# A change to a kernel

A Trainium2 kernel in raw Bass for eight cores. Each change is traced through the code before it is run; then its result is given, and at the end why.

## The inputs

From the reference program:

~~~python
D_MODEL = 1024
BATCH = 4
SEQ = 8192
DEPTH = 1
N_MEM = 256
HEAD_DIM = 64
N_ATTN_HEADS = 8
N_MEM_HEADS = 4
POOL_WINDOWS = (2, 4, 8, 16)
N_POOL_GROUPS = 4
POOL_GROUP_DIM = 64
D_ATTN = N_ATTN_HEADS * HEAD_DIM
D_POOL = N_POOL_GROUPS * POOL_GROUP_DIM
D_XMEM = N_MEM_HEADS * HEAD_DIM
D_MIX = D_ATTN + D_POOL + D_XMEM
D_IN = 3 * D_ATTN + D_POOL + D_XMEM
DILATED = ((128, 1), (512, 4), (2048, 16))
BLK = 128
D_FF = 4 * D_MODEL
EPS = 1e-6
kernel_name = 'hymba_dilated_pool_memory_layer'
def setup_inputs(seed: int = 0) -> dict:
    key = jax.random.key(seed)
    ks = jax.random.split(key, 13)
    def nrm(k, shape, fan_in):
        return jax.random.normal(k, shape, jnp.float32) * (fan_in ** -0.5)
    def gain(k, shape):
        return 1.0 + 0.1 * jax.random.normal(k, shape, jnp.float32)
    return {
        'x': jax.random.normal(ks[0], (BATCH, SEQ, D_MODEL), jnp.float32),
        'mem': jax.random.normal(ks[1], (BATCH, N_MEM, D_MODEL), jnp.float32),
        'g_mix': gain(ks[2], (DEPTH, D_MODEL)),
        'w_in': nrm(ks[3], (DEPTH, D_MODEL, D_IN), D_MODEL),
        'g_mem': gain(ks[4], (DEPTH, D_MODEL)),
        'w_mem_kv': nrm(ks[5], (DEPTH, D_MODEL, 2 * D_XMEM), D_MODEL),
        'w_pool': nrm(ks[6], (DEPTH, N_POOL_GROUPS, POOL_GROUP_DIM, POOL_GROUP_DIM), POOL_GROUP_DIM),
        'pool_scale': gain(ks[7], (DEPTH, D_POOL)),
        'w_out': nrm(ks[8], (DEPTH, D_MIX, D_MODEL), D_MIX),
        'g_ffn': gain(ks[9], (DEPTH, D_MODEL)),
        'w_ff1': nrm(ks[10], (DEPTH, D_MODEL, D_FF), D_MODEL),
        'w_ff2': nrm(ks[11], (DEPTH, D_FF, D_MODEL), D_FF),
        'g_final': gain(ks[12], (D_MODEL,)),
    }
~~~

## The kernel

This version passes the check below. Parts that the changes do not touch are left out, as marked.

~~~python
import math
import numpy as np
from contextlib import ExitStack
import concourse.bass as bass
import concourse.mybir as mybir
from concourse.bass_utils import run_bass_kernel_spmd
F32 = mybir.dt.float32
BF16 = mybir.dt.bfloat16
AF = mybir.ActivationFunctionType
ALU = mybir.AluOpType
D = 1024
SEQ = 8192
NB = 4
TOK = 512
NHALO = 4
NOWN = 8
NT = NHALO + NOWN
LAST = NT - 1
EPS = 1e-6
NRING = 3
KSLOTS = 2
NPB = 4
NBATCH = 24
P_V, P_K, P_Q, P_UM = 0, 1, 2, 3
P_WOUT = 4
P_FF1 = 6
P_FF2 = 14
P_KVM = 22
NPIECES = 23
G_MIX, G_FFN, G_FIN, G_MEM = 0, 1, 2, 3
SLOT = {P_V: 0, P_UM: 1, P_K: 2}
PROJ = {"v": P_V, "k": P_K, "q": P_Q, "u": P_UM}
KORD = (6, 7, 4, 5, 0, 1, 2, 3)
PARTS = ((0, 256), (256, 384), (384, 512))
NRAW = 8
class Signal:
    def __init__(self, sem, known):
        self.sem, self.known = sem, known
        self.value, self.after, self.passed = 0, {}, {}
    def up(self, event, by=1):
        self.value += by
        self.after[event] = self.value
        return self.sem, by
    def wait_ge(self, engine, event):
        value = self.known[event] if self.known else 1
        if self.passed.get(str(engine.engine), 0) < value:
            self.passed[str(engine.engine)] = value
            engine.wait_ge(self.sem, value)
    def wait_last(self, engine):
        engine.wait_ge(self.sem, max(self.known.values()) if self.known else 1)
def xbuf(j):
    return (1, 0, 2, 1, 0, 1)[j] if j <= NHALO + 1 else (j + 1) % 2
def merged(groups, side):
    side = sorted(side, key=lambda t: t[0])
    out, p = [], 0
    for s, g in enumerate(groups):
        while p < len(side) and side[p][0] <= s:
            out += side[p][1]
            p += 1
        out += g
    for _, g in side[p:]:
        out += g
    return out
# ... lines 64 to 83 left out
PIECES = ring_pieces()
POOL_STEPS = {True: 14, False: 10}
def pos_square(kind, j, at, pitch):
    return [(at + pitch * k, [("sq", kind, j, k)]) for k in range(8)]
def pos_norm(kind, j, at, pitch):
    return [(at + pitch * k, [("norm", kind, j, k)]) for k in range(8)]
def ends_pair(i):
    return i in (1, 3) or (i >= 4 and (i - 4) % 5 == 4)
def out_chunk(i):
    return 6 + i // 2 if i < 4 else (i - 4) // 5
def pos_attention(j, pitch, at=0):
    out = []
    for i in range(0, NBATCH, 2):
        p0 = at + pitch * i
        out.append((p0, [("front", j, i), ("front", j, i + 1)]))
        out.append((p0 + 2, [("back", j, i, "pool")]))
        out.append((p0 + (4 if ends_pair(i) else 3), [("back", j, i + 1, "pool")]))
        out += [(p0 + 4, [("shiftk", j, out_chunk(b))]) for b in (i, i + 1) if ends_pair(b) and i >= 4 and j < LAST]
    return out
def issues(order):
    out, n = [], 3
    for step in order:
# ... lines 106 to 116 left out
def halo_order():
    o = []
    for k in range(8):
        o.append(("chunk", 0, k))
        if k % 2 == 1:
            o.append(("stir", k, (5, 5, 3, 0)[k // 2]))
    o.append(("xload", "sp", 3, "h"))
    for q in range(4):
        o += [("castw", P_K, q, "act"), ("ksweep", 0, q)]
    o += [("castw", P_V, 0, "act"), ("castw", P_V, 1, "dve"), ("castw", P_V, 2, "act"), ("stat", "mix", 0),
          ("castw", P_V, 3, "dve"), ("column", 0)]
    o += [("kout", 0, ol) for ol in range(4)] + [("vsweep", 0, q) for q in range(4)] + [("vrest", 0)]
    o += [("chunk", 1, k) for k in range(8)] + [("xload", "sp", 4, "h")]
    o += [("vout", 0, b) for b in (3, 0, 1, 2)] + [("hput", 0)] + [("ksweep", 1, q) for q in range(4)]
    o += [("stat", "mix", 1), ("column", 1)] + [("kout", 1, ol) for ol in range(4)]
    o += [("chunk", 2, k) for k in range(8)] + [("vsweep", 1, q) for q in range(4)] + [("vrest", 1)]
    o += [("chunk", 3, k) for k in range(2)] + [("vout", 1, b) for b in (3, 0, 1, 2)] + [("hput", 1)]
    o += [("ksweep", 2, q) for q in range(3)] + [("stat", "mix", 2), ("column", 2), ("loadum",), ("ksweep", 2, 3)]
    o += [("chunk", 3, k) for k in range(2, 8)] + [("kout", 2, ol) for ol in range(4)]
    o += [("vsweep", 2, q) for q in range(4)] + [("stat", "mix", 3)] + [("norm", "mix", 3, k) for k in range(8)]
    o += [("vrest", 2), ("loadmem",)]
    o += [("vout", 2, b) for b in (3, 0, 1, 2)] + [("hput", 2)] + [("ksweep", 3, q) for q in range(4)]
    o += [("sq", "mix", 4, k) for k in range(4)] + [("kout", 3, 0), ("kout", 3, 1)]
    o += [("sq", "mix", 4, k) for k in range(4, 8)] + [("kout", 3, 2), ("kout", 3, 3)]
    o += [("vsweep", 3, q) for q in range(4)] + [("stat", "mix", 4), ("margin",)]
    o += [("norm", "mix", 4, k) for k in range(8)] + [("vrest", 3), ("xload", "sp", 5, "h")]
    o += [("vout", 3, b) for b in range(4)] + [("vread", 3), ("hget",)]
    return o
def first_projections():
    j = NHALO
    groups = [[("usweep", q)] for q in range(4)] + [[("proj", j, "v", b, 2)] for b in range(4)]
    groups[-1] = groups[-1] + [("vread", j)]
    groups += [[("proj", j, n, ol, 2)] for n in "kq" for ol in range(4)] + [[("mem", n)] for n in range(4)]
    side = [(8, [("writeback",)])]
    side += pos_square("mem", 0, 0, 0.3) + [(5, [("stat", "mem", 0)])] + pos_norm("mem", 0, 5.2, 0.3)
    side += pos_square("mix", j + 1, 7, 0.5) + [(15, [("stat", "mix", j + 1)])] + pos_norm("mix", j + 1, 15.3, 0.5)
    side += [(5.5 + 0.6 * n, [("pool", j, n)]) for n in range(POOL_STEPS[True] + 1)] + [(16.5, [("maps", j)])]
    return merged(groups, side) + [("xload", "pool", j, "r"), ("xload", "pool", j + 2, "h")]
def first_attention():
# ... lines 156 to 158 left out
    for name, ol in (("k", 0), ("k", 1), ("q", 0), ("k", 2), ("q", 1), ("k", 3)):
        left += [(0, ("proj", j, name, ol, 0)), (9 + 5 * ol, ("proj", j, name, ol, 1))]
    o, used, fronts, kept = [], 0, 0, None
    def fill(n):
        while n and left and fronts >= left[0][0]:
            step = left.pop(0)[1]
            if step[2] == "k" and step[4] == 1:
                o.append(("shiftk", NHALO, step[3]))
            o.append(step)
            n -= 1
# ... lines 169 to 194 left out
    first, last = j == NHALO, j == LAST
# ... lines 196 to 219 left out
    def release():
        now = list(held)
        held.clear()
        held.extend(("rawsq",) + g[1:] for g in now if g[0] == "scale")
        return now
# ... lines 225 to 239 left out
    first, last = j == NHALO, j == LAST
# ... lines 241 to 272 left out
def full_order():
    o = halo_order() + first_projections() + first_attention()
    for j in range(NHALO, NT):
        o += mix_order(j) + ffn_order(j)
    return issues(o)
def mm_banks(order):
    out, n = {}, 0
    for step in order:
# ... lines 281 to 284 left out
        elif name in ("mem", "wout", "ff1", "ff2part"):
# ... lines 286 to 297 left out
def score_banks(order):
    out, n = {}, 0
    for step in order:
        if step[0] in ("front", "maps") or step[:2] == ("stat", "ffn") and step[2] > NHALO:
            out[step] = n % 2
            n += 1
    return out
# ... lines 305 to 309 left out
    for step in order:
# ... lines 311 to 322 left out
def piece_end(step):
    name = step[0]
    if name == "wout" and step[2] % 4 == 3 or name == "ff1" and step[2] % 4 == 3:
        return step
    if name == "ff2" and step[3] % 2 == 1 and step[4] == 1:
        return step[:4]
    if name == "proj" and step[4] and step[3] == 3:
        return step[:4]
    return None
def emit(nc, known):
    order = full_order()
    MM, SC, SQB = mm_banks(order), score_banks(order), square_buffers(order)
    PIECE = {}
    for n, (pi, j, _, _) in enumerate(PIECES[3:], 3):
        PIECE[pi, j] = n
    def din(name, shape, dtype=F32):
        return nc.dram_tensor(name, shape, dtype, kind="ExternalInput").ap()
    xh = din("xh", [NHALO + NOWN, 128, 8, TOK])
    xr = din("xr", [NOWN, 128, 8, TOK])
# ... lines 342 to 344 left out
    cE1 = din("cE1", [128, 8, 2, 128], BF16)
    cE4 = din("cE4", [128, 8, 2, 128], BF16)
    cM16 = din("cM16", [96, 3, 8, 32], BF16)
    cwpool = din("cwpool", [128, 2, 128])
    csm = din("csm", [128, 8])
    cpc = din("cpc", [128, 2, 16])
    outd = nc.dram_tensor("out", [NOWN, 128, 8, TOK], F32, kind="ExternalOutput").ap()
    sc = nc.dram_tensor("wscratch", [NPIECES, 128, 4096], BF16).ap()
    vs = nc.dram_tensor("vscratch", [3, TOK, 768], BF16).ap()
    vsh = nc.dram_tensor("hscratch", [NHALO - 1, TOK, 768], BF16).ap()
    signals = {}
    with ExitStack() as es:
        def sb(name, shape, dtype):
            return es.enter_context(nc.sbuf_tensor(name, shape, dtype))
        def psum(name, shape, dtype):
            return es.enter_context(nc.psum_tensor(name, shape, dtype))
        def signal(name):
            signals[name] = Signal(es.enter_context(nc.semaphore(name)), known.get(name))
            return signals[name]
        ring = [sb(f"ring{i}", [128, 4096], BF16) for i in range(NRING)]
        KT = sb("KT", [128, 4, KSLOTS * TOK], BF16)
        Vd1 = sb("Vd1", [128, 5, 4 * 192], BF16)
        Vd4 = sb("Vd4", [128, KSLOTS, 4, 4 * 192], BF16)
        K16 = sb("K16", [128, 4, 16, 3, 32], BF16)
        V16 = sb("V16", [128, 16, 4 * 192], BF16)
        Q = sb("Q", [128, 4, 16, 32], BF16)
        QM = sb("QM", [128, 2, TOK], BF16)
        U = sb("U", [128, 2, 16 + TOK], F32)
# ... lines 373 to 378 left out
        X = [sb(f"X{i}", [128, 8, TOK], F32) for i in range(2)]
# ... lines 380 to 405 left out
        half = [scb[i // 2][:, i % 2, :] for i in range(4)]
# ... lines 407 to 413 left out
        RAW = ["P0", "P1", "P2", "P3", "rt0", "rt1", "sq0", "sq1"]
        thirds = [sq[0][:].bitcast(BF16)[:, 0:TOK], sq[0][:].bitcast(BF16)[:, TOK:2 * TOK], sq[1][:].bitcast(BF16)[:, 0:TOK]]
        xq_in = [[signal(f"xq{i}_{h}") for h in range(4)] for i in range(2)]
        x_in = {(q, i, h): signal(f"x_{q}{i}_{h}") for q in ("sp", "pool") for i in range(3) for h in range(2)
                if q == "sp" or i < 2}
        staged_in = {P_K: [signal(f"stk{h}") for h in range(4)], P_V: [signal(f"stv{h}") for h in range(4)]}
        ring_in = [signal(f"ring_in{s}") for s in range(NRING)]
        ring_cast = [signal(f"ring_cast{s}") for s in range(NRING)]
        ring_back = [signal(f"ring_back{s}") for s in range(NRING)]
        q_in, q_back, kvm_in, mem_in = signal("q_in"), signal("q_back"), signal("kvm_in"), signal("mem_in")
        const_in, gc_in, csm_in, cpc_in = signal("const_in"), signal("gc_in"), signal("csm_in"), signal("cpc_in")
        col_in = [signal(f"col_in{i}") for i in range(2)]
        v_out = {q: [signal(f"v_out_{q}{b}") for b in range(4)] for q in ("sp", "pool")}
        v_in = {q: [signal(f"v_in_{q}{i}") for i in range(2)] for q in ("sp", "pool")}
        v16_in, hput_in = signal("v16_in"), [signal(f"hput{i}") for i in range(NHALO - 1)]
        stored = [[signal(f"stored{i}_{h}") for h in range(2)] for i in range(2)]
        last_io = [signal(f"last{k}") for k in range(8)]
        keyed, valued_h, summed_pe = signal("halo_keys"), signal("halo_values"), signal("norm_sums")
        margined, used_u = signal("halo_u"), signal("first_u")
        mm_done, scored, weighed, mapped = signal("mm_done"), signal("scored"), signal("weighed"), signal("mapped")
        gained_a, squared, rooted, copied_a = signal("gained_a"), signal("squared"), signal("rooted"), signal("copied_a")
        cast_a, exped, denom, relued = signal("cast_a"), signal("exped"), signal("denom"), signal("relued")
        raw_sq, split_a, y_pooled = signal("raw_sq"), signal("split_a"), signal("y_pooled")
        gained_v, summed, normed, copied_v = signal("gained_v"), signal("summed"), signal("normed"), signal("copied_v")
        cast_v, masked, numer, resid = signal("cast_v"), signal("masked"), signal("numer"), signal("resid")
        relu_sq, scaled, split_v, pooled = signal("relu_sq"), signal("scaled"), signal("split_v"), signal("pooled")
        set_v, v_copied, finished, y_last = signal("set_v"), signal("v_copied"), signal("finished"), signal("y_last")
        filled, y_mixed, shifted = signal("filled"), signal("y_mixed"), signal("shifted")
        pe, act, dve, pool, sp = nc.tensor, nc.scalar, nc.vector, nc.gpsimd, nc.sync
        queue = {"sp": sp, "pool": pool, "act": act}
        back_of = {P_V: (ring_back[0], P_V), P_UM: (ring_back[1], P_UM), P_K: (ring_back[2], P_K), P_Q: (q_back, P_Q)}
        back_of |= {pi: (ring_back[n % NRING], n) for n, (pi, _, _, back) in enumerate(PIECES) if back}
        def h_of(j):
            return h2T if j <= NHALO + 1 and j % 2 == 1 else hT
        def tokens(kind, j):
            return PARTS[j] if kind == "part" else (0, 256) if kind == "mem" else (0, TOK)
        def acc_of(kind, j):
            lo, hi = tokens(kind, j)
            if kind == "mem":
                return val[:, lo:hi]
            return (acc[j % 2] if kind == "mix" and j <= NHALO + 1 else acc[1] if kind in ("fin", "part") else acc[0])[:, lo:hi]
        def x_of(kind, j):
            lo, hi = tokens(kind, j)
            if kind == "mem":
                return memf
            return X[LAST % 2][:, :, lo:hi] if kind == "part" else X[xbuf(j)] if kind == "mix" else X[j % 2]
        def x_landed(engine, j, k):
            if j <= 1:
                xq_in[xbuf(j)][k // 2].wait_ge(engine, ("h", j))
            else:
                x_in["sp" if j <= NHALO + 1 else "pool", xbuf(j), k // 4].wait_ge(engine, ("h", j))
        def h_ready(j, k):
            if j < NHALO - 1:
                (gained_a if k % 2 == 0 else gained_v).wait_ge(pe, ("mix", j, k))
            else:
                normed.wait_ge(pe, ("mix", j, k))
        def landed(n):
            (ring_in if PIECES[n][2] else ring_cast)[n % NRING].wait_ge(pe, n)
        def slot_free(engine, n, ended):
            mm_done.wait_ge(engine, ended)
            old = PIECES[n - NRING][0]
            if n < 2 * NRING or PIECES[n - NRING][3]:
                back_of[old][0].wait_ge(engine, back_of[old][1])
        def has_terms(kind, j):
            return kind == "mix" and j > NHALO + 1 or kind == "ffn" and NHALO < j < LAST
# ... lines 479 to 508 left out
        def tensor_program():
            free = {}
            def take(*banks):
                for bank in banks:
                    for done, event in free.pop(bank, ()):
                        done.wait_ge(pe, event)
            def product(out, lhs, rhs, k, n):
                return pe.matmul(out, lhsT=lhs, rhs=rhs, start=k == 0, stop=k == n - 1)
            def halo_tokens(j, k, b):
                t = h_of(j)[:, k, :]
                return t.rearrange("p (a s) -> p a s", s=4)[:, :, b] if j < NHALO - 1 else t[:, b * 128:(b + 1) * 128]
            def halo_values(j, ks, bs):
# ... lines 521 to 523 left out
                for k in ks:
                    (cast_v if k // 2 % 2 else cast_a).wait_ge(pe, (P_V, k // 2))
                    h_ready(j, k)
                    for b in bs:
# ... lines 528 to 533 left out
            def a_ready(j, f):
                if j in (NHALO, LAST) and f < NRAW:
                    raw_sq.wait_ge(pe, (j, f))
                else:
                    relu_sq.wait_ge(pe, (j, f))
            for step in order:
# ... lines 540 to 545 left out
                elif name == "ksweep":
                    _, j, q = step
                    w = ring[SLOT[P_K]][:].rearrange("p (k c) -> p k c", k=8)
                    for k in (2 * q, 2 * q + 1):
                        cast_a.wait_ge(pe, (P_K, k // 2))
                        h_ready(j, k)
                        for ol in range(4):
# ... lines 553 to 651 left out
                elif name == "front":
# ... lines 653 to 655 left out
                    if i < 4:
                        copied_a.wait_ge(pe, ("mem", 3))
                        (copied_v if j == NHALO + 1 else copied_a).wait_ge(pe, ("u", j, 2 + i // 2))
                    else:
                        pr = (i - 4) // 5
                        (copied_v if j == NHALO + 1 else copied_a).wait_ge(pe, ("k", j, pr))
                        copied_a.wait_ge(pe, ("q", j, pr))
                        if i == 8 and j > NHALO:
                            shifted.wait_ge(pe, (j - 1, 3))
                    for c0, nc_, l, q in bt["qk"]:
                        for hh in range(2):
# ... lines 667 to 675 left out
                elif name == "back":
                    _, j, i, _ = step
                    bt, P = batch(j, i), Pbuf[i % NPB]
                    if i >= 4:
                        filled.wait_ge(pe, "last")
                        n = (i - 4) % 5
                        if n < 2 and j == NHALO + 1:
                            v_copied.wait_ge(pe, 3)
                        elif n < 2:
                            copied_a.wait_ge(pe, ("v", j, 3))
                            if j == NHALO:
                                set_v.wait_ge(pe, ("v", j, 3))
                        elif n == 2:
                            v_in["sp" if j <= NHALO + 1 else "pool"][j % 2].wait_ge(pe, j)
                            if j == NHALO:
                                v_in["sp"][(j - 1) % 2].wait_ge(pe, j - 1)
                        elif n == 4:
                            v16_in.wait_ge(pe, j - 2)
                        masked.wait_ge(pe, (j, i))
                    else:
                        set_v.wait_ge(pe, "vmA")
                        exped.wait_ge(pe, (j, i))
                    n = len(bt["pv"])
                    for hh in range(2):
                        if bt["first"]:
                            take(f"ob{hh}")
                        v0, by_residue = bt["v0"] + 64 * hh, ob[hh][:].rearrange("p (r i) -> p r i", r=16)
# ... lines 703 to 727 left out
                elif name == "wout":
# ... lines 729 to 733 left out
                    for m, k in enumerate(KORD):
# ... lines 735 to 738 left out
                        else:
                            y_mixed.wait_ge(pe, (j, k))
                        ins = product(mm[b][:], w[:, k, (d % 4) * 128:(d % 4) * 128 + 128], yT[:, k, :], m, 8)
                    ins.then_inc(*mm_done.up(step))
# ... lines 743 to 795 left out
        def scalar_program():
# ... lines 797 to 802 left out
            def square(kind, j, k):
                buf, (lo, hi) = SQB[kind, j, k], tokens(kind, j)
                for done, event in free.get(buf, ()):
                    done.wait_ge(act, event)
                act.activation(out=wide[buf][:, 0:hi - lo], in_=x_of(kind, j)[:, k, :], func=AF.Square).then_inc(
                    *squared.up((kind, j, k)))
                if (kind, j, k) != ("part", len(PARTS) - 1, 7):
                    free[buf] = [(summed, (kind, j, max(k, 1)))]
            for step in order:
# ... lines 812 to 835 left out
                elif name == "split" and step[3] % 2 == 0:
# ... lines 837 to 840 left out
                    else:
                        split_v.wait_ge(act, (kind, j, 1))
                    act.copy(out=thirds[n // 2], in_=acc_of(kind, j)).then_inc(*split_a.up((kind, j, n)))
                elif name == "stat":
                    _, kind, j = step
# ... lines 846 to 859 left out
                elif name == "column":
                    j = step[1]
                    rooted.wait_ge(act, ("mix", j))
                    if j == 2:
                        copied_a.wait_ge(act, ("v", 0, 2))
                    act.dma_start(out=colr[j % 2][:], in_=acc_of("mix", j)[0:1, :].rearrange("o (a s) -> o a s", s=4)
                                  ).then_inc(*col_in[j % 2].up(j, 16))
                elif name == "castw" and step[3] == "act":
                    _, pi, h, _ = step
                    staged_in[pi][h].wait_ge(act, pi)
                    act.copy(out=ring[SLOT[pi]][:, 1024 * h:1024 * h + 1024], in_=staged[pi][h]).then_inc(
                        *cast_a.up((pi, h)))
                elif name == "kout" and step[1] == NHALO - 1:
                    _, j, ol = step
                    keyed.wait_ge(act, (j, ol))
                    act.copy(out=KT[:, ol, j % KSLOTS * TOK:(j % KSLOTS + 1) * TOK], in_=half[ol]).then_inc(*copied_a.up(("k", j, ol)))
                elif name == "vout":
                    _, j, b = step
                    bank = (ob[0], ob[1], mm[1], mm[0])[b][:].rearrange("p (c s d) -> p c s d", c=4, s=2)
                    valued_h.wait_ge(act, (j, b))
                    if j < NHALO - 1:
                        col_in[j % 2].wait_ge(act, j)
                        if j == 2:
                            hput_in[0].wait_ge(act, 0)
                        act.activation(out=Vd4[:, j % 2, b, :].rearrange("p (c s d) -> p c s d", c=4, s=3)[:, :, 0::2, :],
                                       in_=bank, func=AF.Copy, scale=colr[j % 2][:, b:b + 1]).then_inc(
                            *copied_a.up(("v", j, b)))
                    else:
                        act.copy(out=Vd1[:, (4 * j + b) % 5, :].rearrange("p (c s d) -> p c s d", c=4, s=3)[:, :, 0::2, :],
                                 in_=bank).then_inc(*copied_a.up(("v", j, b)))
                elif name == "usweep" and step[1] == 3:
                    for ol in range(4):
                        used_u.wait_ge(act, ol)
# ... lines 893 to 895 left out
                        else:
                            ins = act.copy(out=QM[:, ol - 2, :].rearrange("p (r c) -> p r c", r=16),
                                           in_=half[ol].rearrange("p (c r) -> p r c", r=16))
                        ins.then_inc(*copied_a.up(("u", NHALO, ol)))
                elif name == "proj" and step[4]:
                    _, j, what, i, _ = step
                    bank = mm[MM[step[:4]]]
                    if what == "v" and j != NHALO + 1:
# ... lines 904 to 908 left out
                        act.copy(out=Vd1[:, (4 * j + i) % 5, :].rearrange("p (c s d) -> p c s d", c=4, s=3)[:, :, 0::2, :],
                                 in_=bank[:].rearrange("p (c s d) -> p c s d", c=4, s=2)).then_inc(*copied_a.up((what, j, i)))
                    elif what == "k" and j != NHALO + 1:
                        mm_done.wait_ge(act, step[:4])
                        s = j % KSLOTS
                        if j > NHALO:
                            shifted.wait_ge(act, (j - 1, i))
                        act.copy(out=KT[:, i, s * TOK:(s + 1) * TOK], in_=bank[:]).then_inc(*copied_a.up((what, j, i)))
                    elif what == "q":
                        mm_done.wait_ge(act, step[:4])
                        act.copy(out=Q[:, i, :, :], in_=bank[:].rearrange("p (c r) -> p r c", r=16)).then_inc(
                            *copied_a.up((what, j, i)))
                    elif what == "u" and i > 1 and j != NHALO + 1:
                        mm_done.wait_ge(act, step[:4])
                        act.copy(out=QM[:, i - 2, :].rearrange("p (r c) -> p r c", r=16),
                                 in_=bank[:].rearrange("p (c r) -> p r c", r=16)).then_inc(*copied_a.up((what, j, i)))
                elif name == "mem":
                    n = step[1]
                    bank = mm[MM[step]][:, 0:256]
                    mm_done.wait_ge(act, step)
                    if n < 2:
                        act.copy(out=kmT[:, n, :], in_=bank).then_inc(*copied_a.up(step))
                    else:
                        set_v.wait_ge(act, "vmA")
                        act.copy(out=vmA[:, n - 2, :].rearrange("p (c s d) -> p c s d", c=2, s=3)[:, :, 0::2, :],
                                 in_=bank.rearrange("p (c s d) -> p c s d", c=2, s=2)).then_inc(*copied_a.up(step))
                elif name == "front":
                    _, j, i = step
# ... lines 937 to 1001 left out
        def vector_program():
# ... lines 1003 to 1022 left out
            for step in order:
                name = step[0]
                if name == "chunk":
                    _, j, k = step
                    if j < NHALO - 1 and k % 2 == 1:
# ... lines 1028 to 1031 left out
                        dve.tensor_scalar(out=h_of(j)[:, k, :], in0=X[xbuf(j)][:, k, :], scalar1=gc[:, G_MIX, k:k + 1],
                                          scalar2=None, op0=ALU.mult).then_inc(*gained_v.up(("mix", j, k)))
                    add_square("mix", j, k)
                elif name == "sq":
# ... lines 1036 to 1042 left out
                elif name == "castw" and step[3] == "dve":
                    _, pi, h, _ = step
                    staged_in[pi][h].wait_ge(dve, pi)
                    dve.tensor_copy(out=ring[SLOT[pi]][:, 1024 * h:1024 * h + 1024], in_=staged[pi][h]).then_inc(
                        *cast_v.up((pi, h)))
                elif name == "kout" and step[1] < NHALO - 1:
                    _, j, ol = step
                    keyed.wait_ge(dve, (j, ol))
                    rooted.wait_ge(dve, ("mix", j))
                    dve.tensor_tensor(out=K16[:, ol, :, j, :], in0=acc_of("mix", j).rearrange("p (i r) -> p r i", r=16),
                                      in1=half[ol].rearrange("p (i r) -> p r i", r=16), op=ALU.mult).then_inc(
                        *copied_v.up(("k", j, ol)))
                elif name == "margin":
                    set_v.wait_ge(dve, "U")
                    margined.wait_ge(dve, 1)
                    for ol in range(2):
                        dve.tensor_copy(out=U[:, ol, 0:16], in_=half[1][:, 16 * ol:16 * ol + 16]).then_inc(
                            *copied_v.up(("margin", ol)))
                elif name == "norm":
                    _, kind, j, k = step
# ... lines 1063 to 1069 left out
                    dve.scalar_tensor_tensor(out=out, in0=x, scalar=gc[:, g, k:k + 1], in1=acc_of(kind, j), op0=ALU.mult,
                                             op1=ALU.mult).then_inc(*normed.up((kind, j, k)))
                elif name == "proj" and step[4]:
                    _, j, what, i, _ = step
                    bank = mm[MM[step[:4]]]
                    if what == "v" and j == NHALO:
                        copied_a.wait_ge(dve, (what, j, i))
                        dve.memset(Vd1[:, (4 * j + i) % 5, :].rearrange("p (c s d) -> p c s d", c=4, s=3)[:, :, 1, :],
                                   1.0).then_inc(*set_v.up((what, j, i)))
# ... lines 1079 to 1084 left out
                    elif what == "k" and j == NHALO + 1:
                        s = j % KSLOTS
                        mm_done.wait_ge(dve, step[:4])
                        shifted.wait_ge(dve, (j - 1, i))
                        dve.tensor_copy(out=KT[:, i, s * TOK:(s + 1) * TOK], in_=bank[:]).then_inc(*copied_v.up((what, j, i)))
                    elif what == "u" and i < 2:
# ... lines 1091 to 1101 left out
                elif name == "front" and step[2] >= 4:
# ... lines 1103 to 1105 left out
                    P = Pbuf[i % NPB][0:bt["keys"]].rearrange("p h (a q) -> p h a q", a=a)
                    const_in.wait_ge(dve, "all")
                    exped.wait_ge(dve, (j, i))
                    dve.tensor_tensor(out=P, in0=P, in1=m, op=ALU.mult).then_inc(*masked.up((j, i)))
                elif name == "back" and ends_pair(step[2]):
                    _, j, i, e = step
# ... lines 1112 to 1118 left out
                    if e == "dve":
                        denom.wait_ge(dve, (j, i))
                        numer.wait_ge(dve, (j, i, 1))
                        dve.tensor_tensor(out=yT[:, ch, :], in0=val[:], in1=den[:], op=ALU.mult).then_inc(*y_last.up((j, ch)))
                    y_before = (y_last if e == "dve" else y_mixed, (j, ch))
                elif name == "pool":
# ... lines 1125 to 1131 left out
                elif name == "gain" and step[2] % 2 == 1:
                    _, j, d = step
                    resid.wait_ge(dve, ("wout", j, d))
                    dve.tensor_scalar(out=hT[:, d, :], in0=X[j % 2][:, d, :], scalar1=gc[:, G_FFN, d:d + 1], scalar2=None,
                                      op0=ALU.mult).then_inc(*gained_v.up(("raw", j, d)))
                elif name == "scale":
                    _, j, f = step
                    r = wide[RAW[f]]
                    relued.wait_ge(dve, (j, f))
                    rooted.wait_ge(dve, ("ffn", j))
                    dve.tensor_tensor(out=r, in0=r, in1=acc_of("ffn", j), op=ALU.mult).then_inc(*scaled.up((j, f)))
                elif name == "asq":
                    _, j, f = step
# ... lines 1145 to 1147 left out
                    if j == NHALO and f < 16:
                        for b in range(4):
                            v_out["sp"][b].wait_ge(dve, NHALO + 1)
                    dve.tensor_tensor(out=aT[:, f % 16, :], in0=r, in1=r, op=ALU.mult).then_inc(*relu_sq.up((j, f)))
                elif name == "ff2" and step[4]:
                    _, j, h, d, _ = step
# ... lines 1154 to 1162 left out
                elif name == "finish":
# ... lines 1164 to 1168 left out
                    dve.tensor_tensor(out=x, in0=x, in1=acc_of("part", i).unsqueeze(1).to_broadcast([128, k1 - k0, hi - lo]),
                                      op=ALU.mult).then_inc(*finished.up((i, k0)))
        def pool_step(j, n):
            W = 16 + TOK
# ... lines 1173 to 1175 left out
            if n == 0:
                csm_in.wait_ge(dve, "scales")
                for ol in range(2):
                    (copied_a if j == NHALO else copied_v).wait_ge(dve, ("u", j, ol))
                if j == NHALO:
                    copied_v.wait_ge(dve, ("margin", 1))
# ... lines 1182 to 1214 left out
        def load_x(q, j, kind, h):
# ... lines 1216 to 1230 left out
            source = xh[j] if kind == "h" else xr[j - NHALO]
            queue[q].dma_start(out=X[i][:, 4 * h:4 * h + 4, :], in_=source[:, 4 * h:4 * h + 4, :]).then_inc(
                *x_in[q, i, h].up((kind, j), 16))
        def put_v(q, j, b):
            e = queue[q]
            if j >= NHALO + 2:
                v16_in.wait_ge(e, j - 3)
            if j in (NHALO, NHALO + 1):
                set_v.wait_ge(e, ("v", j, b))
            else:
                copied_a.wait_ge(e, ("v", j, b))
            source = vt[:, b, :] if j == NHALO + 1 else Vd1[:, (4 * j + b) % 5, :]
            e.dma_start(out=vs[j % 3][b * 128:(b + 1) * 128, :], in_=source).then_inc(*v_out[q][b].up(j, 16))
        def get_v(q, j):
            e = queue[q]
            for b in range(4):
                v_out[q][b].wait_ge(e, j)
            if j > NHALO:
                weighed.wait_ge(e, (j - 1, NBATCH - 1, 1))
            else:
                hput_in[j - 2].wait_ge(e, j - 2)
            e.dma_start(out=Vd4[:, j % KSLOTS, :, :].rearrange("p r e -> p (r e)"),
                        in_=vs[j % 3].rearrange("(c r) e -> c (r e)", r=4)).then_inc(*v_in[q][j % 2].up(j, 16))
        def far_values(j):
            source = vs[j % 3] if j >= NHALO - 1 else vsh[j]
            pool.dma_start(out=V16[32 * (j % 3):32 * (j % 3) + 32, :, :].rearrange("p r e -> p (r e)"),
                           in_=source.rearrange("(i r) e -> i (r e)", r=16)).then_inc(*v16_in.up(j, 16))
        def gpsimd_program():
            ended = None
            csm_in.wait_ge(pool, "scales")
            for s in range(2):
                for r in range(4):
                    pool.tensor_copy(out=Vd4[:, s, r, :].rearrange("p (c s d) -> p c s d", c=4, s=3)[:, :, 1, :],
                                     in_=csm_t[:, 0:1].unsqueeze(1).to_broadcast([128, 4, 64])).then_inc(
                        *filled.up((s, r)))
            for b in range(4):
                pool.tensor_copy(out=Vd1[:, (4 * (NHALO - 1) + b) % 5, :].rearrange("p (c s d) -> p c s d", c=4, s=3)[:, :, 1, :],
                                 in_=csm_t[:, 0:1].unsqueeze(1).to_broadcast([128, 4, 64])).then_inc(
                    *filled.up("last" if b == 3 else ("d1", b)))
            for step in order:
# ... lines 1271 to 1277 left out
                    squared.wait_ge(pool, ("mix", 2, 7))
                    gained_a.wait_ge(pool, ("mix", 2, 6))
                    gained_v.wait_ge(pool, ("mix", 2, 7))
                    pool.dma_start(out=aT_lo, in_=wall[P_Q]).then_inc(*q_in.up(P_Q, 16))
                    pool.dma_start(out=aT_hi, in_=wall[P_KVM]).then_inc(*kvm_in.up(P_KVM, 16))
                    pool.dma_start(out=wpool[:], in_=cwpool).then_inc(*const_in.up("pool map", 16))
                    pool.dma_start(out=E1[:], in_=cE1).then_inc(*const_in.up("near masks", 16))
                    pool.dma_start(out=E4[:], in_=cE4).then_inc(*const_in.up("middle masks", 16))
                    pool.dma_start(out=M16[:], in_=cM16).then_inc(*const_in.up("all", 16))
                elif name == "hget":
                    cast_v.wait_ge(pool, (P_V, 3))
                    cast_a.wait_ge(pool, (P_V, 2))
                    for j in range(NHALO - 1):
                        hput_in[j].wait_ge(pool, j)
                        far_values(j)
                elif name == "shiftk":
                    _, j, pr = step
                    scored.wait_ge(pool, (j, 4 + 5 * pr + 4))
                    pool.tensor_copy(out=K16[:, pr, :, (j - 1) % 3, :],
                                     in_=KT[:, pr, (j - 1) % 2 * TOK:((j - 1) % 2 + 1) * TOK].rearrange("p (i r) -> p r i", r=16)
                                     ).then_inc(*shifted.up((j, pr)))
                elif name == "shift":
                    j = step[1]
                    weighed.wait_ge(pool, (j, NBATCH - 1, 1))
                    far_values(j - 1)
                elif name == "xload" and step[1] == "pool":
                    for h in range(2):
# ... lines 1305 to 1307 left out
                elif name == "back" and ends_pair(step[2]) and step[3] == "pool":
# ... lines 1309 to 1315 left out
                    numer.wait_ge(pool, (j, i, 1))
                    pool.tensor_tensor(out=yT[:, ch, :], in0=val[:], in1=den[:], op=ALU.mult).then_inc(*y_mixed.up((j, ch)))
                elif name == "issue" and not PIECES[step[1]][2]:
                    n = step[1]
# ... lines 1320 to 1330 left out
        def sync_program():
            ended = None
            for h in range(4):
                sp.dma_start(out=X[xbuf(0)][:, 2 * h:2 * h + 2, :], in_=xh[0][:, 2 * h:2 * h + 2, :]).then_inc(
                    *xq_in[xbuf(0)][h].up(("h", 0), 16))
            for pi in (P_K, P_V):
# ... lines 1337 to 1339 left out
            for h in range(4):
                sp.dma_start(out=X[xbuf(1)][:, 2 * h:2 * h + 2, :], in_=xh[1][:, 2 * h:2 * h + 2, :]).then_inc(
                    *xq_in[xbuf(1)][h].up(("h", 1), 16))
            for h in range(2):
                sp.dma_start(out=X[xbuf(2)][:, 4 * h:4 * h + 4, :], in_=xh[2][:, 4 * h:4 * h + 4, :]).then_inc(
                    *x_in["sp", xbuf(2), h].up(("h", 2), 16))
            sp.dma_start(out=cpc_t[:], in_=cpc).then_inc(*cpc_in.up("counts", 16))
            for step in order:
                name = step[0]
                ended = piece_end(step) or ended
                if name == "xload" and step[1] == "sp":
                    if step[2] == NHALO + 1:
                        ring_cast[SLOT[P_UM]].wait_ge(sp, P_UM)
                    for h in range(2):
                        load_x("sp", step[2], step[3], h)
                elif name == "vout" and step[1] == NHALO - 1:
                    filled.wait_ge(sp, "last")
                    put_v("sp", NHALO - 1, step[2])
                elif name == "proj" and step[4] and step[2] == "v" and step[1] <= NHALO + 1:
                    put_v("sp", step[1], step[3])
                elif name == "hput":
                    j = step[1]
                    copied_a.wait_ge(sp, ("v", j, 2))
                    filled.wait_ge(sp, "last")
                    sp.dma_start(out=vsh[j].rearrange("(c r) e -> c (r e)", r=4),
                                 in_=Vd4[:, j % 2, :, :].rearrange("p r e -> p (r e)")).then_inc(*hput_in[j].up(j, 16))
                elif name == "vread" and step[1] <= NHALO + 1:
                    get_v("sp", step[1])
                elif name == "writeback":
                    mm_done.wait_ge(sp, ("proj", NHALO, "v", 3))
                    for pi in (P_V, P_K, P_UM):
                        s = SLOT[pi]
                        sp.dma_start(out=sc[pi], in_=ring[s][:]).then_inc(*ring_back[s].up(pi, 16))
                    q_in.wait_ge(sp, P_Q)
                    sp.dma_start(out=sc[P_Q], in_=aT_lo).then_inc(*q_back.up(P_Q, 16))
# ... lines 1375 to 1403 left out
def build_nc():
    known = emit(bass.Bass("TRN2", target_bir_lowering=False), {})
    nc = bass.Bass("TRN2", target_bir_lowering=False)
    assert emit(nc, known) == known
    return nc
def _consts():
# ... lines 1410 to 1416 left out
    for h in range(8):
# ... lines 1418 to 1422 left out
        for back in range(2):
            rel = 32 * back + c // 4 - a // 4
            E4[:, h, 1 - back, :] += np.where((a % 4 == c % 4) & (rel >= 0), np.exp(-sd * np.maximum(rel, 0.0)), 0.0)
        for turn in range(3):
            rel = 32 * ((turn - g - 2) % 3 + 2) + q - i
            ok = (rel >= 0) & (rel <= 128)
            M16[:, turn, h, :] = np.where(ok, np.exp(-sd * np.where(ok, rel, 0.0)), 0.0)
    E1 = E1.reshape(128, 8, 2, 8, 16).transpose(0, 1, 2, 4, 3).reshape(128, 8, 2, 128)
    E4 = E4[:, :, ::-1].reshape(128, 8, 2, 32, 4).transpose(0, 1, 2, 4, 3).reshape(128, 8, 2, 128)
    return [np.ascontiguousarray(t.astype(np.float32)) for t in (E1, E4, M16)]
def _feature_major(t, perm):
    n = t.shape[0] // TOK
    t = t.reshape(n, TOK, 8, 128)
    if perm:
        t = t.reshape(n, TOK // 16, 16, 8, 128).transpose(0, 2, 1, 3, 4).reshape(n, TOK, 8, 128)
    return np.ascontiguousarray(t.transpose(0, 3, 2, 1))
def _unpack(o):
    n = o.shape[0]
    t = o.transpose(0, 3, 2, 1).reshape(n, 16, TOK // 16, D).transpose(0, 2, 1, 3)
    return np.ascontiguousarray(t).reshape(n * TOK, D)
def _prepare_inputs(x, mem, g_mix, w_in, g_mem, w_mem_kv, w_pool, pool_scale, w_out, g_ffn, w_ff1, w_ff2, g_final):
    f = lambda a: np.ascontiguousarray(np.asarray(a, dtype=np.float32))
    x, mem = f(x), f(mem)
    E1, E4, M16 = _consts()
    gcol = np.stack([f(g).reshape(8, 128).T for g in (g_mix[0], g_ffn[0], g_final, g_mem[0])], axis=1)
    wi, wo, w1, w2 = f(w_in)[0], f(w_out)[0], f(w_ff1)[0], f(w_ff2)[0]
    def piece_k(w):
        return w.reshape(8, 128, 512).transpose(1, 0, 2).reshape(128, 4096)
# ... lines 1451 to 1470 left out
    for core in range(8):
        b, half = core // 2, core % 2
        xh = np.zeros(((NHALO + NOWN) * TOK, D), np.float32)
# ... lines 1474 to 1477 left out
        csm = np.zeros((128, 8), np.float32)
        csm[:, 0] = float(half)
        cpc = np.ones((128, 2, 16), np.float32)
        for ch in range(2):
            csm[:, 1 + ch] = ps[ch * 128:(ch + 1) * 128]
            for hf in range(2):
                w = wins[2 * ch + hf]
                csm[64 * hf:64 * hf + 64, 3 + ch] = 1.0 / w
                if half == 0:
                    t = np.arange(16)
                    cpc[64 * hf:64 * hf + 64, ch, :] = (w / np.minimum(t + 1, w))[None, :]
        m = dict(shared)
        m.update(xh=_feature_major(xh, False), xr=_feature_major(xh[NHALO * TOK:], True),
                 memd=np.ascontiguousarray(mem[b].reshape(256, 8, 128).transpose(2, 1, 0)), csm=csm, cpc=cpc)
        in_maps.append(m)
    return in_maps
_NC_CACHE = {}
def kernel(x, mem, g_mix, w_in, g_mem, w_mem_kv, w_pool, pool_scale, w_out, g_ffn, w_ff1, w_ff2, g_final):
    in_maps = _prepare_inputs(x, mem, g_mix, w_in, g_mem, w_mem_kv, w_pool, pool_scale, w_out, g_ffn, w_ff1, w_ff2,
                              g_final)
    if "nc" not in _NC_CACHE:
        _NC_CACHE["nc"] = build_nc()
    nc = _NC_CACHE["nc"]
    res = run_bass_kernel_spmd(nc, in_maps, core_ids=list(range(8)))
    out = np.zeros((NB, SEQ, D), np.float32)
    for core in range(8):
        b, half = core // 2, core % 2
        out[b, half * (SEQ // 2):(half + 1) * (SEQ // 2)] = _unpack(res.results[core]["out"])
    return out
~~~

## The check

Each version is built for the chip and then run in the instruction-level simulator with its race detector on. The run must end, and the outputs must be finite and agree with the reference within bounds. A version can fail by a data race, a semaphore race, a deadlock, NaN or inf, wrong values, a read of memory that it has not written, or a refusal by the build. The simulator fills memory that was never written with NaN and refuses most reads of bytes that still belong to an earlier tile. The race detector takes semaphore waits and drains, with what follows from them, as order. Queue order serves between TensorE's matmuls and transposes, except in the row-tile case below; on another engine it does not order a compute instruction's write after an earlier compute instruction's read, whatever the distance. It also counts as data races, when nothing orders them, two engines on one PSUM bank and 32-partition quadrant, reads included; two matmuls from different row tiles of one tiling mode into one bank and quadrant; and two Pool instructions in which different Q7 cores both read or both write the same 16 partitions, the cores being counted from each operand's start partition. A wait on an engine's compute instruction covers its earlier compute instructions. Most reads of SBUF or PSUM bytes last written under another tensor's name are refused, padding included.

## Change 1, to the kernel above

~~~diff
--- before.py
+++ after.py
@@ -127,20 +127,20 @@
           ("castw", P_V, 3, "dve"), ("column", 0)]
     o += [("kout", 0, ol) for ol in range(4)] + [("vsweep", 0, q) for q in range(4)] + [("vrest", 0)]
     o += [("chunk", 1, k) for k in range(8)] + [("xload", "sp", 4, "h")]
-    o += [("vout", 0, b) for b in (3, 0, 1, 2)] + [("hput", 0)] + [("ksweep", 1, q) for q in range(4)]
+    o += [("vout", 0, b) for b in (3, 0, 1, 2)] + [("spread", 0)] + [("ksweep", 1, q) for q in range(4)]
     o += [("stat", "mix", 1), ("column", 1)] + [("kout", 1, ol) for ol in range(4)]
     o += [("chunk", 2, k) for k in range(8)] + [("vsweep", 1, q) for q in range(4)] + [("vrest", 1)]
-    o += [("chunk", 3, k) for k in range(2)] + [("vout", 1, b) for b in (3, 0, 1, 2)] + [("hput", 1)]
-    o += [("ksweep", 2, q) for q in range(3)] + [("stat", "mix", 2), ("column", 2), ("loadum",), ("ksweep", 2, 3)]
+    o += [("chunk", 3, k) for k in range(2)] + [("vout", 1, b) for b in (3, 0, 1, 2)]
+    o += [("ksweep", 2, q) for q in range(3)] + [("stat", "mix", 2), ("column", 2), ("loadum",), ("spread", 1), ("ksweep", 2, 3)]
     o += [("chunk", 3, k) for k in range(2, 8)] + [("kout", 2, ol) for ol in range(4)]
     o += [("vsweep", 2, q) for q in range(4)] + [("stat", "mix", 3)] + [("norm", "mix", 3, k) for k in range(8)]
     o += [("vrest", 2), ("loadmem",)]
-    o += [("vout", 2, b) for b in (3, 0, 1, 2)] + [("hput", 2)] + [("ksweep", 3, q) for q in range(4)]
+    o += [("vout", 2, b) for b in (3, 0, 1, 2)] + [("spread", 2)] + [("ksweep", 3, q) for q in range(4)]
     o += [("sq", "mix", 4, k) for k in range(4)] + [("kout", 3, 0), ("kout", 3, 1)]
     o += [("sq", "mix", 4, k) for k in range(4, 8)] + [("kout", 3, 2), ("kout", 3, 3)]
     o += [("vsweep", 3, q) for q in range(4)] + [("stat", "mix", 4), ("margin",)]
     o += [("norm", "mix", 4, k) for k in range(8)] + [("vrest", 3), ("xload", "sp", 5, "h")]
-    o += [("vout", 3, b) for b in range(4)] + [("vread", 3), ("hget",)]
+    o += [("vout", 3, b) for b in range(4)] + [("vread", 3)]
     return o
 def first_projections():
     j = NHALO
@@ -351,7 +351,6 @@
     outd = nc.dram_tensor("out", [NOWN, 128, 8, TOK], F32, kind="ExternalOutput").ap()
     sc = nc.dram_tensor("wscratch", [NPIECES, 128, 4096], BF16).ap()
     vs = nc.dram_tensor("vscratch", [3, TOK, 768], BF16).ap()
-    vsh = nc.dram_tensor("hscratch", [NHALO - 1, TOK, 768], BF16).ap()
     signals = {}
     with ExitStack() as es:
         def sb(name, shape, dtype):
@@ -425,7 +424,7 @@
         col_in = [signal(f"col_in{i}") for i in range(2)]
         v_out = {q: [signal(f"v_out_{q}{b}") for b in range(4)] for q in ("sp", "pool")}
         v_in = {q: [signal(f"v_in_{q}{i}") for i in range(2)] for q in ("sp", "pool")}
-        v16_in, hput_in = signal("v16_in"), [signal(f"hput{i}") for i in range(NHALO - 1)]
+        v16_in = signal("v16_in")
         stored = [[signal(f"stored{i}_{h}") for h in range(2)] for i in range(2)]
         last_io = [signal(f"last{k}") for k in range(8)]
         keyed, valued_h, summed_pe = signal("halo_keys"), signal("halo_values"), signal("norm_sums")
@@ -438,7 +437,7 @@
         cast_v, masked, numer, resid = signal("cast_v"), signal("masked"), signal("numer"), signal("resid")
         relu_sq, scaled, split_v, pooled = signal("relu_sq"), signal("scaled"), signal("split_v"), signal("pooled")
         set_v, v_copied, finished, y_last = signal("set_v"), signal("v_copied"), signal("finished"), signal("y_last")
-        filled, y_mixed, shifted = signal("filled"), signal("y_mixed"), signal("shifted")
+        filled, y_mixed, shifted, spread = signal("filled"), signal("y_mixed"), signal("shifted"), signal("spread")
         pe, act, dve, pool, sp = nc.tensor, nc.scalar, nc.vector, nc.gpsimd, nc.sync
         queue = {"sp": sp, "pool": pool, "act": act}
         back_of = {P_V: (ring_back[0], P_V), P_UM: (ring_back[1], P_UM), P_K: (ring_back[2], P_K), P_Q: (q_back, P_Q)}
@@ -690,7 +689,10 @@
                             if j == NHALO:
                                 v_in["sp"][(j - 1) % 2].wait_ge(pe, j - 1)
                         elif n == 4:
-                            v16_in.wait_ge(pe, j - 2)
+                            if j == NHALO:
+                                spread.wait_ge(pe, (NHALO - 2, 3))
+                            else:
+                                v16_in.wait_ge(pe, j - 2)
                         masked.wait_ge(pe, (j, i))
                     else:
                         set_v.wait_ge(pe, "vmA")
@@ -880,7 +882,7 @@
                     if j < NHALO - 1:
                         col_in[j % 2].wait_ge(act, j)
                         if j == 2:
-                            hput_in[0].wait_ge(act, 0)
+                            spread.wait_ge(act, (0, 3))
                         act.activation(out=Vd4[:, j % 2, b, :].rearrange("p (c s d) -> p c s d", c=4, s=3)[:, :, 0::2, :],
                                        in_=bank, func=AF.Copy, scale=colr[j % 2][:, b:b + 1]).then_inc(
                             *copied_a.up(("v", j, b)))
@@ -1049,8 +1051,9 @@
                     _, j, ol = step
                     keyed.wait_ge(dve, (j, ol))
                     rooted.wait_ge(dve, ("mix", j))
-                    dve.tensor_tensor(out=K16[:, ol, :, j, :], in0=acc_of("mix", j).rearrange("p (i r) -> p r i", r=16),
-                                      in1=half[ol].rearrange("p (i r) -> p r i", r=16), op=ALU.mult).then_inc(
+                    dve.tensor_tensor(out=K16[:, ol, :, j, :].rearrange("p (b y) i -> p y i b", b=4),
+                                      in0=acc_of("mix", j).rearrange("p (y i b) -> p y i b", y=4, b=4),
+                                      in1=half[ol].rearrange("p (y i b) -> p y i b", y=4, b=4), op=ALU.mult).then_inc(
                         *copied_v.up(("k", j, ol)))
                 elif name == "margin":
                     set_v.wait_ge(dve, "U")
@@ -1248,13 +1251,12 @@
             if j > NHALO:
                 weighed.wait_ge(e, (j - 1, NBATCH - 1, 1))
             else:
-                hput_in[j - 2].wait_ge(e, j - 2)
+                spread.wait_ge(e, (j - 2, 3))
             e.dma_start(out=Vd4[:, j % KSLOTS, :, :].rearrange("p r e -> p (r e)"),
                         in_=vs[j % 3].rearrange("(c r) e -> c (r e)", r=4)).then_inc(*v_in[q][j % 2].up(j, 16))
         def far_values(j):
-            source = vs[j % 3] if j >= NHALO - 1 else vsh[j]
             pool.dma_start(out=V16[32 * (j % 3):32 * (j % 3) + 32, :, :].rearrange("p r e -> p (r e)"),
-                           in_=source.rearrange("(i r) e -> i (r e)", r=16)).then_inc(*v16_in.up(j, 16))
+                           in_=vs[j % 3].rearrange("(i r) e -> i (r e)", r=16)).then_inc(*v16_in.up(j, 16))
         def gpsimd_program():
             ended = None
             csm_in.wait_ge(pool, "scales")
@@ -1284,12 +1286,13 @@
                     pool.dma_start(out=E1[:], in_=cE1).then_inc(*const_in.up("near masks", 16))
                     pool.dma_start(out=E4[:], in_=cE4).then_inc(*const_in.up("middle masks", 16))
                     pool.dma_start(out=M16[:], in_=cM16).then_inc(*const_in.up("all", 16))
-                elif name == "hget":
+                elif name == "spread":
+                    j = step[1]
                     cast_v.wait_ge(pool, (P_V, 3))
-                    cast_a.wait_ge(pool, (P_V, 2))
-                    for j in range(NHALO - 1):
-                        hput_in[j].wait_ge(pool, j)
-                        far_values(j)
+                    copied_a.wait_ge(pool, ("v", j, 2))
+                    for y in range(4):
+                        pool.tensor_copy(out=V16[32 * j:32 * j + 32, y::4, :],
+                                         in_=Vd4[32 * y:32 * y + 32, j % 2, :, :]).then_inc(*spread.up((j, y)))
                 elif name == "shiftk":
                     _, j, pr = step
                     scored.wait_ge(pool, (j, 4 + 5 * pr + 4))
@@ -1357,12 +1360,6 @@
                     put_v("sp", NHALO - 1, step[2])
                 elif name == "proj" and step[4] and step[2] == "v" and step[1] <= NHALO + 1:
                     put_v("sp", step[1], step[3])
-                elif name == "hput":
-                    j = step[1]
-                    copied_a.wait_ge(sp, ("v", j, 2))
-                    filled.wait_ge(sp, "last")
-                    sp.dma_start(out=vsh[j].rearrange("(c r) e -> c (r e)", r=4),
-                                 in_=Vd4[:, j % 2, :, :].rearrange("p r e -> p (r e)")).then_inc(*hput_in[j].up(j, 16))
                 elif name == "vread" and step[1] <= NHALO + 1:
                     get_v("sp", step[1])
                 elif name == "writeback":
@@ -1433,8 +1430,10 @@
 def _feature_major(t, perm):
     n = t.shape[0] // TOK
     t = t.reshape(n, TOK, 8, 128)
-    if perm:
+    if perm == "residues":
         t = t.reshape(n, TOK // 16, 16, 8, 128).transpose(0, 2, 1, 3, 4).reshape(n, TOK, 8, 128)
+    elif perm == "halo":
+        t = t.reshape(n, TOK // 16, 4, 4, 8, 128).transpose(0, 3, 1, 2, 4, 5).reshape(n, TOK, 8, 128)
     return np.ascontiguousarray(t.transpose(0, 3, 2, 1))
 def _unpack(o):
     n = o.shape[0]
@@ -1487,7 +1486,9 @@
                     t = np.arange(16)
                     cpc[64 * hf:64 * hf + 64, ch, :] = (w / np.minimum(t + 1, w))[None, :]
         m = dict(shared)
-        m.update(xh=_feature_major(xh, False), xr=_feature_major(xh[NHALO * TOK:], True),
+        far = (NHALO - 1) * TOK
+        m.update(xh=np.concatenate([_feature_major(xh[:far], "halo"), _feature_major(xh[far:], "")]),
+                 xr=_feature_major(xh[NHALO * TOK:], "residues"),
                  memd=np.ascontiguousarray(mem[b].reshape(256, 8, 128).transpose(2, 1, 0)), csm=csm, cpc=cpc)
         in_maps.append(m)
     return in_maps
~~~

### Trace

1. The diff, in order.
 - `halo_order`: `("hput", j)` becomes `("spread", j)`. For j = 1 it moves behind `("loadum",)`; `("hget",)` goes.
 - DRAM `vsh` and the four-step path through it go, with the `hput_in` signals. A signal `spread` is added.
 - PE `back`, n == 4: at j = 4 it waits `spread (2, 3)`, otherwise `v16_in` j-2.
 - ACT `vout`, j = 2: it waits `spread (0, 3)`.
 - DVE `kout`, j < 3: new views of `K16`, `acc` and `half`.
 - `get_v` waits `spread (j-2, 3)`; `far_values` reads only `vs`.
 - Pool: `hget` becomes four `tensor_copy` from `Vd4` to `V16` per tile. SP `hput` goes.
 - Host: tiles 0 to 2 of `xh` get a new token order; `xr` keeps the residue order.

2. Host order. The reshape to (n, 32, 4, 4, 8, 128) splits token t = 16i + 4Y + B, and `transpose(0, 3, 1, 2, 4, 5)` gives n, B, i, Y. The position is therefore 128B + 4i + Y. With y = B and b = Y, position 128y + 4i + b holds token 16i + 4b + y.

3. Do the keys agree with that? `"p (y i b) -> p y i b", y=4, b=4` reads position 128y + 4i + b. The output view `"p (b y) i -> p y i b"` places it at residue 4b + y, index i. Token 16i + r with r = 4b + y belongs exactly there. The operands have three free dimensions of 4, 32, 4 on each side, with only `half` in PSUM. Keys are right.

4. Values: `halo_tokens` takes `"p (a s) -> p a s", s=4` at `[:, :, b]`, so partition a is position 4a + b, or a = 32y + i. `colr` is cut the same way, `"o (a s) -> o a s"`, so the scale follows its token. The spread writes `V16[32 * j:32 * j + 32, y::4, :]`: the b-th member of `y::4` is r = y + 4b. For y = 1, b = 2, i = 5: Vd4 partition 37, slot 2, holds token 80 + 9, and it lands at r = 9, row 32j + 5. Both sides are [32, 4, 768] in BF16, starting at partitions 0, 32, 64 or 96. All 16 residues are covered by y = 0..3. No value error arises.

5. The other uses of tiles 0 to 2 are printed as `chunk`, `stir`, `stat`, `ksweep`, `vsweep`, `vrest`, `column`, `kout`, `vout`. Sums over features go column by column, so a column permutation is harmless to them. Tile 3 supplies the margin of U and its own K and V; `_feature_major(xh[far:], "")` leaves it in plain order.

6. Buffer reuse. `vout` goes in order 3, 0, 1, 2, so `copied_a ("v", j, 2)` covers all four ACT writes of a tile. Vd4 slot 0 is rewritten by `vout` 2 after `spread (0, 3)`. Slot 1 is rewritten by `get_v(3)` after `spread (1, 3)`, and slot 0 by `get_v(4)` after `spread (2, 3)`. A wait for y = 3 covers y = 0..2. These writes are ordered behind the Pool reads.

7. V16 before the spread: `hget` waited `cast_v (P_V, 3)` and `cast_a (P_V, 2)`; the second wait is dropped. ACT issues `castw P_V 2` before any `vout`, and `copied_a ("v", 0, 2)` is a later ACT instruction, so the order is kept. `far_values(3)` in `shift` follows `weighed (4, 23, 1)`, behind the PE reads that waited for `spread (2, 3)`.

8. Cycle check. Pool order is spread 0, loadum, spread 1, loadmem, spread 2. ACT's `vout` 2 needs only spread 0; `get_v(3)` on SP comes later in the order. The left-out `loadum` waits are unseen, but nothing printed makes them depend on spread 1. `v16_in` first rises for j = 3, and j = 5 waits for 3. No cycle is seen.

9. The middle columns of Vd4. Who writes them? At the start of `gpsimd_program`, `pool.tensor_copy(out=Vd4[:, s, r, :]...[:, :, 1, :], ...)` on 128 partitions signals `filled.up((s, r))`. ACT writes only `[:, :, 0::2, :]`. The removed `hput` had `filled.wait_ge(sp, "last")` before it read the whole of Vd4. The spread also reads all 768 columns, fill included. Its waits are `cast_v.wait_ge(pool, (P_V, 3))` and `copied_a.wait_ge(pool, ("v", j, 2))`, and neither names `filled`.

10. Does either wait imply `filled`? The printed ACT `vout` waits are `valued_h`, `col_in` and, for j = 2, `spread`. `cast_v` follows `staged_in`, a load. Printed waits on `filled` stand in PE `back` at i >= 4, in SP `vout` 3 and, before the change, in `hput`. All remaining ones come after spread 0. Pool's left-out lines at the loop head precede the `loadmem` body, and the printed part shows no wait on `filled` there; `loadum` comes after spread 0 in any case.

11. Can Pool's own queue order stand in? The Trainium skill's GPSIMD Engine Reference says that consecutive Pool instructions are no barrier between the Q7 cores, and that a reader of partitions another core wrote needs a wait on the producer's semaphore. By the check's count, the fill's core 2 serves partitions 32 to 47, since its operand starts at 0. The spread with y = 1 starts at 32, so core 0 serves 32 to 47 of `Vd4`. Core 0 thus reads what core 2 wrote.

12. The read-read clause meets the same pair: the fills read `csm_t[:, 0:1]` with core 2 on partitions 32 to 47, and spread (0, 1) reads those partitions with core 0. For writes, spread (1, 0) writes `V16` partitions 32 to 63 with cores 0 and 1, where the fills wrote with cores 2 and 3. Nothing printed orders any of these pairs. This would be reported at spread (0, 1), whatever time separates them.

13. Among the four copies of one tile, cores 0 and 1 write the same rows 32j to 32j + 31 at disjoint residues and read disjoint partitions. They do not conflict with one another.

14. Weighing. Layout, coverage, reuse and progress close. What remains is that the `filled` wait vanished with `hput`, while the new Pool copies start at other partitions than the fills and so use other cores. It is met at the first tile on every schedule. The simulated values would probably be right, so the forecast is a report of unordered Pool accesses, a data race.

Verdict before the run: it fails with a data race (chance of passing: 9 in 100).

### Result

The version failed with a data race.

~~~text
RaceCondition: Single-core race (core 0)
READ(Vd4) without proper synchronization with prior op WRITE(Vd4) which is Pool instruction #5, but this READ is only synchronized with Pool instructions through #4.
Prior Instruction I-17705 :  PL TensorCopy out=[dt.bfloat16@Vd4_set+64:[[6144, 128], [192, 4], [1, 64]]] in=[dt.float32@csm_t_set:[[8, 128], [0, 4], [0, 64]]]  update:S[filled]++1
Current Instruction I-17719 :  PL TensorCopy out=[dt.bfloat16@V16_set:[[12288, 32], [3072, 4], [1, 768]]] in=[dt.bfloat16@Vd4_set:[[6144, 32], [1, 3072]]]  update:S[spread]++1
~~~

## Why change 1 failed

Another version passed the same check. Against the failing version (the hunks that bear on the fault; 4 others are left out):

~~~diff
--- before.py
+++ after.py
@@ -1286,13 +1287,6 @@
                     pool.dma_start(out=E1[:], in_=cE1).then_inc(*const_in.up("near masks", 16))
                     pool.dma_start(out=E4[:], in_=cE4).then_inc(*const_in.up("middle masks", 16))
                     pool.dma_start(out=M16[:], in_=cM16).then_inc(*const_in.up("all", 16))
-                elif name == "spread":
-                    j = step[1]
-                    cast_v.wait_ge(pool, (P_V, 3))
-                    copied_a.wait_ge(pool, ("v", j, 2))
-                    for y in range(4):
-                        pool.tensor_copy(out=V16[32 * j:32 * j + 32, y::4, :],
-                                         in_=Vd4[32 * y:32 * y + 32, j % 2, :, :]).then_inc(*spread.up((j, y)))
                 elif name == "shiftk":
                     _, j, pr = step
                     scored.wait_ge(pool, (j, 4 + 5 * pr + 4))
@@ -1360,6 +1354,14 @@
                     put_v("sp", NHALO - 1, step[2])
                 elif name == "proj" and step[4] and step[2] == "v" and step[1] <= NHALO + 1:
                     put_v("sp", step[1], step[3])
+                elif name == "spread":
+                    j = step[1]
+                    filled.wait_ge(sp, "last")
+                    cast_v.wait_ge(sp, (P_V, 3))
+                    copied_a.wait_ge(sp, ("v", j, 2))
+                    for y in range(4):
+                        sp.dma_start(out=V16[32 * j:32 * j + 32, y::4, :], in_=Vd4[32 * y:32 * y + 32, j % 2, :, :]).then_inc(
+                            *spread[j].up(y, 16))
                 elif name == "vread" and step[1] <= NHALO + 1:
                     get_v("sp", step[1])
                 elif name == "writeback":
~~~

The message pairs I-17705, a Pool write of `Vd4` at offset 64 over 128 partitions (slot 0, r = 0 of the fill), with I-17719, whose operands fit `spread` j = 0, y = 0: `Vd4` from partition 0, 32 rows of 3072. The copy reads all of slot 0, the fill's middle columns included. Its only waits are `cast_v.wait_ge(pool, (P_V, 3))` and `copied_a.wait_ge(pool, ("v", j, 2))`; neither follows from `filled`. The change removed `hput`, whose `filled.wait_ge(sp, "last")` protected the read in the passing kernel. The deciding rule comes from the check and the message: Pool's queue order is not a wait, even here, where both operands start at 0 and the same cores serve the rows.

The repair drops the Pool copies (first hunk shown) and issues four SP DMAs per tile behind `filled.wait_ge(sp, "last")` (second hunk shown). "last" belongs to the twelfth fill and covers the eleven before it, so the order is really cured.

On a chip, y = 1 to 3 read with cores 0 and 1 what other cores filled, which the GPSIMD Engine Reference says needs a wait. The reported y = 0 pair is same-core. Further fills and two long waits likely separate them; harm is not run.

The trace in hindsight. Steps 9 and 10 decided it: the missing `filled` wait is the reported fault. Step 12 is false in "reported at spread (0, 1)": the message names the copy at y = 0. Step 14 is false in saying that the copies "start at other partitions than the fills and so use other cores": that holds for y = 1 to 3, while y = 0 starts at 0 and uses cores 0 and 1, as the fill does there. The cross-core pairs of steps 11 and 12 are further faults that this run did not report; the passing version has no Pool copy in `spread`, so it has none of them. Step 8 left the `loadum` waits unseen; the passing version issues the spread from SP, so its run does not test the Pool order of that step. Step 3 placed `acc` outside PSUM; its allocation is not printed, but `column` issues a DMA from it, and a DMA cannot read PSUM, so the step holds.

To carry over. When a DMA that reads a buffer is replaced by Pool copies, list the waits the removed block held and keep each one that no other kept wait covers, the wait for Pool's own earlier fills included, since Pool's queue order is no substitute.
